# A change to a kernel

A Trainium2 kernel in Tile for eight cores. Each change is traced through the code before it is run; then its result is given, and at the end why.

## The inputs

From the reference program:

~~~python
D_MODEL = 1024
BATCH = 1
SEQ = 1024
DEPTH = 1
A_GROUPS = 4
A_GROUP_CH = 128
A_CHUNK = 128
A_WIDTH = A_GROUPS * A_GROUP_CH
B_HEADS = 4
B_HEAD_DIM = 128
B_CONV = 4
B_CHUNK = 64
B_WIDTH = B_HEADS * B_HEAD_DIM
C_PATTERNS = ((128, 1), (512, 4), (2048, 16))
C_GROUPS = 3
C_HEADS = 4
C_HEAD_DIM = 128
C_BLOCK = 128
C_WIDTH = C_HEADS * C_HEAD_DIM
C_QK_W = C_GROUPS * C_WIDTH
REL_BUCKETS = 32
REL_MAX_DIST = 2048
N_BRANCH = 3
BRANCH_W = 512
N_IN = 2 * A_WIDTH + 4 * B_WIDTH + 2 * B_HEADS + 2 * C_QK_W + C_WIDTH + N_BRANCH * D_MODEL
MOE_GROUPS = 4
MOE_EXPERTS_PER_GROUP = 8
MOE_EXPERTS = MOE_GROUPS * MOE_EXPERTS_PER_GROUP
MOE_TOPK = 2
MOE_FF = 512
MOE_BLOCK = 128
EPS = 1e-6
kernel_name = 'hybrid_gated_parallel_mixers_hier_moe'
~~~

The reference program's inputs, by name, type and shape, before any split over the cores:

~~~text
x: bfloat16 [1, 1024, 1024]
norm_mix_g: bfloat16 [1, 1024]
w_in: bfloat16 [1, 1024, 9736]
a_ln_g: bfloat16 [1, 512]
a_ln_b: bfloat16 [1, 512]
a_w_s: bfloat16 [1, 4, 128, 128]
a_b_s: bfloat16 [1, 4, 128]
b_conv_w: bfloat16 [1, 4, 1536]
b_a_log: bfloat16 [1, 4]
b_dt_bias: bfloat16 [1, 4]
b_norm_g: bfloat16 [1, 128]
rel_bias: bfloat16 [32, 12]
w_branch: bfloat16 [1, 3, 512, 1024]
w_out: bfloat16 [1, 1024, 1024]
norm_ffn_g: bfloat16 [1, 1024]
w_group: bfloat16 [1, 1024, 4]
w_expert: bfloat16 [1, 1024, 32]
w1: bfloat16 [1, 32, 1024, 512]
w3: bfloat16 [1, 32, 1024, 512]
w2: bfloat16 [1, 32, 512, 1024]
final_norm_g: bfloat16 [1024]
~~~

## The kernel

This version passes the check below. Parts that the changes do not touch are left out, as marked.

~~~python
import math
import ml_dtypes
import numpy as np
import concourse.bass as bass
from concourse import mybir
from concourse.libnrt import PhysicalAddress
from concourse.replica_groups import get_dma_mask_from_physical, logical_to_physical_core_id
F = mybir.dt.float32
BF = mybir.dt.bfloat16
H = mybir.dt.float16
FR = mybir.dt.float32r
A = mybir.ActivationFunctionType
OP = mybir.AluOpType
AX = mybir.AxisListType
RG = [list(range(8))]
NEG = -30000.0
BIG = 1.0e30
def input_shard_spec():
    r8 = ("core_a", "core_b", "hbm")
    return {
        "w1": (None, r8, None, None),
        "w3": (None, r8, None, None),
        "w2": (None, r8, None, None),
    }
def _route_to_rank0(arm):
    rank = arm.logical % 8
    dst = logical_to_physical_core_id(arm.logical - rank, arm.node_id_4)
    pa = PhysicalAddress.from_phys(dst, node_id=arm.node_id_4)
    mask = get_dma_mask_from_physical(arm.pa.phys, dst)
    while bin(mask).count("1") > 8:
        mask &= mask - 1
    assert bin(mask).count("1") == 8 and pa.rid == arm.pa.rid
    return rank, {"pid": pa.pnc, "routing_id": pa.rid, "dma_engine_mask": mask}
def _bucket(dist):
    n = np.maximum(dist, 0)
    large = 16 + (np.log(np.maximum(n, 1) / 16) / math.log(2048 / 16) * 16).astype(np.int32)
    large = np.minimum(large, 31)
    return np.where(n < 16, n, large).astype(np.int32)
# ... lines 39 to 60 left out
def _consts():
    i = np.arange(128)
    same = (i[:, None] // 64) == (i[None, :] // 64)
    ident = np.eye(128)
# ... lines 65 to 70 left out
    rows = [
# ... lines 72 to 74 left out
        np.tile(i[None, :] + 1, (128, 1)),
# ... lines 76 to 84 left out
NCON = 11
RB0 = 60 * 1024
RC0 = RB0 + 76 * 1024
NBYTES = {F: 4, BF: 2, H: 2, FR: 4, mybir.dt.int32: 4}
class Region:
    def __init__(self, pool, base):
        self.pool, self.top, self.tags = pool, base, {}
    def reserve(self, key, size, bufs=1):
        self.tags[key] = [self.top, size, bufs, 0]
        self.top += size * bufs
    def tile(self, shape, dt, name=None, tag=None, bufs=1, size=None):
        n = NBYTES[dt]
        for d in shape[1:]:
            n *= d
        key = tag or name
        if key not in self.tags:
            slot = (max(n, size or 0) + 63) // 64 * 64
            self.tags[key] = [self.top, slot, bufs, 0]
            self.top += slot * bufs
        ent = self.tags[key]
        base, slot, bufs, cnt = ent
        assert n <= slot, (name, n, slot)
        ent[3] += 1
        return self.pool.tile(shape, dt, name=name, tag="%s_%d" % (key, cnt), offset=base + cnt % bufs * slot)
# ... lines 109 to 111 left out
def kernel(tc, ins, outs):
    nc = tc.nc
    V, S, G, T, Y = nc.vector, nc.scalar, nc.gpsimd, nc.tensor, nc.sync
# ... lines 115 to 141 left out
    scr = nc.dram_tensor("bias_scr", [4, 128, 640], BF)
    def mm(o, l, r, start=True, stop=True, chk=False):
        return T.matmul(o, l, r, start=start, stop=stop, skip_group_check=chk)
    def rsqrt_col(dst, src, eps):
        G.tensor_scalar(dst, src, eps, None, OP.add)
        n = dst.shape[0]
        G.tensor_tensor(dst, dst, neghalf[:n, 0:1].to_broadcast(list(dst.shape)), OP.pow)
    from contextlib import ExitStack
    with ExitStack() as es:
        p0 = es.enter_context(tc.sbuf_pool(name="p0", bufs=1))
        ps = [es.enter_context(tc.psum_pool(name="ps", bufs=1))]
        def pj(shape=(128, 512), dt=F, name="pj"):
            return ps[0].tile(list(shape), dt, tag="pj", bufs=3, name=name)
        def sm(shape=(128, 512), dt=F, name="sm"):
            return ps[0].tile(list(shape), dt, tag="sm", bufs=3, name=name)
        def ga(shape=(128, 512), dt=F, name="ga"):
            return ps[0].tile(list(shape), dt, tag="ga", bufs=2, name=name)
        pm_ = es.enter_context(tc.sbuf_pool(name="pm", bufs=1))
        pA = Region(pm_, 0)
        hc = pA.tile([128, 8, 1024], H, tag="hc", name="hc")
# ... lines 162 to 168 left out
        xB = [p1.tile([128, 1024], BF, name="xB%d" % n, tag="s%d" % n) for n in range(4)]
        for n in range(4):
            Y.dma_start(out=xB[n][:], in_=x[bass.ds(pp * 512 + n * 128, 128), :])
        identb = p0.tile([128, 128], BF, name="identb")
        S.dma_start(out=identb[:], in_=idb_d[:])
        xh = p1.tile([16, 1024], BF, tag="sa2", name="xh")
        S.dma_start(out=xh[:], in_=x[bass.ds(spid % 2 * 496, 16), :])
        con = p0.tile([128, NC0, 128], F, name="con")
        Y.dma_start(out=con[:, 0, :], in_=con_d[:][:, 0, :])
        gm = p0.tile([128, 8], BF, name="gm")
        Y.dma_start(out=gm[:], in_=ins["norm_mix_g"][0].rearrange("(k p) -> p k", p=128))
        per = p0.tile([128, 4], F, name="per")
        Y.dma_start(out=per[:], in_=per_d[:][bass.ds(pid, 1)].rearrange("o a b -> (o a) b"))
        cnm = p1.tile([128, NCON - NC0, 128], F, name="cnm")
        wB = p1.tile([128, 4, 8, 128], BF, tag="wB", name="wB")
        wBv = w_in[:, 1024:3072].rearrange("(k p) (j h c) -> p j k h c", p=128, j=4, h=4)
        wba8 = p1.tile([128, 8, 8], BF, name="wba8")
        def load_wB(j):
            Y.dma_start(
                out=wB[:, j], in_=wBv[:, j, :, bass.ds(hh, 1), :].rearrange("p k o c -> p k (o c)")
            )
        load_wB(1)
        load_wB(0)
        Y.dma_start(out=wba8[:], in_=w_in[:, 3072:3080].rearrange("(k p) c -> p k c", p=128))
        cwb = p1.tile([128, 3, 4], BF, name="cwb")
        cwv = ins["b_conv_w"][0].rearrange("q (j h c) -> c j h q", j=3, h=4)
        def load_cw(j):
            Y.dma_start(out=cwb[:, j, :], in_=cwv[:, j, bass.ds(hh, 1), :].rearrange("c o q -> c (o q)"))
# ... lines 197 to 200 left out
        Y.dma_start(out=cnm[:], in_=con_d[:][:, NC0:NCON, :])
        sc8 = p0.tile([128, 2, 4], BF, name="sc8")
        Y.dma_start(out=sc8[:, 0, :], in_=ins["b_a_log"][0:1, :].to_broadcast([128, 4]))
        Y.dma_start(out=sc8[:, 1, :], in_=ins["b_dt_bias"][0:1, :].to_broadcast([128, 4]))
        load_wB(3)
        Y.dma_start(out=con[:, 1:NC0, :], in_=con_d[:][:, 1:NC0, :])
        ngb = p0.tile([128, 1], BF, name="ngb")
        Y.dma_start(out=ngb[:], in_=ins["b_norm_g"][0].rearrange("(p o) -> p o", o=1))
        wCb = pA.tile([128, 4, 8, 128], BF, tag="wst", bufs=4, name="wCb")
        wCa = pA.tile([128, 4, 8, 128], BF, tag="wst", bufs=4, name="wCa")
        wvu = [pA.tile([128, 8, 512], BF, tag="wst", bufs=4, name="wvu%d" % q) for q in range(2)]
# ... lines 212 to 214 left out
        def ld_C(j):
            src = wCv[:, :, bass.ds(hh, 1), :] if j == 6 else wCq[:, j, :, bass.ds(hh, 1), :]
            return Y.dma_start(out=wC[j], in_=src.rearrange("p k o c -> p k (o c)"))
        for j in (6, 3, 4):
            lastw = ld_C(j)
        def load_wC():
            grd0 = p0.tile([1, 16], H, name="grd0")
            with tc.issue_after(lastw.ins):
                g_ = Y.dma_start(out=grd0[:], in_=ohn[0:1, 0, 0:16])
            with tc.issue_after(g_.ins):
                for j in (5, 0, 1, 2):
                    l_ = ld_C(j)
            for q, c0 in enumerate((512, 0)):
                with tc.issue_after(l_.ins):
                    l_ = Y.dma_start(out=wvu[q][:], in_=w_in[:, c0:c0 + 512].rearrange("(k p) c -> p k c", p=128))
        yd = [nc.dram_tensor("yd%d" % q, [1152, 512], BF) for q in range(2)]
        hd = nc.dram_tensor("h2_all", [1024, 1024], BF)
        rbb = pc.tile([32, 12], BF, name="rbb")
        Y.dma_start(out=rbb[:], in_=ins["rel_bias"][:, :])
        btab = pc.tile([33, 4, 640], BF, tag="lg", bufs=2, name="btab", size=5632)
        Y.dma_start(out=btab[:].rearrange("p a c -> p (a c)"), in_=bt_d[:][bass.ds(pp, 1)].rearrange("o a b -> (o a) b"))
        neghalf = p0.tile([128, 1], F, name="neghalf")
        V.memset(neghalf[:], -0.5)
        epst = p0.tile([128, 1], F, name="epst")
        V.memset(epst[:], 4e-6)
        ident = con[:, C_ID, :]
        gmf = p0.tile([128, 8], F, name="gmf")
        V.tensor_copy(gmf[:], gm[:])
        onesf = p0.tile([128, 128], F, name="onesf")
        G.memset(onesf[:], 1.0)
        onesr = p0.tile([128, 128], FR, name="onesr")
# ... lines 246 to 248 left out
        hi = p1.tile([128, 8, 528], BF, tag="hi", name="hi")
        lo = p1.tile([128, 8, 528], BF, tag="lo", name="lo")
        ss5 = p0.tile([128, 5], F, name="ss5")
        V.memset(ss5[:], 1.0)
        jnk = [p1.tile([128, 1024], BF, name="jnk%d" % q, tag="sq", bufs=2) for q in range(2)]
        pxt = [t(shape=(128, 2, 512), dt=BF, name="pxt") for t in (pj, pj, pj, sm)]
        def stat(n):
            if n % 2:
                V.tensor_tensor_reduce(
                    out=jnk[1][:], in0=xB[n][:], in1=xB[n][:], scale=1.0 / 1024, scalar=0.0,
                    op0=OP.mult, op1=OP.add, accum_out=ss5[:, n:n + 1],
                )
            else:
                S.activation(jnk[0][:], xB[n][:], A.Square, scale=1.0 / 32, accum_out=ss5[:, n:n + 1])
# ... lines 263 to 280 left out
        rs5 = p0.tile([128, 5], F, name="rs5")
        G.tensor_tensor(rs5[:], ss5[:], neghalf[:, 0:1].to_broadcast([128, 5]), OP.pow)
        ssh = p0.tile([16, 1], F, name="ssh")
# ... lines 284 to 287 left out
        rsb = p1.tile([128, 528], F, name="rsb")
# ... lines 289 to 292 left out
        ohi = pc.tile([128, 8, 128], BF, name="ohi")
        olo = pc.tile([128, 8, 128], BF, name="olo")
        ohn = pc.tile([128, 8, 128], H, name="ohn")
# ... lines 296 to 301 left out
        phs = p1.tile([128, 8, 16], F, tag="xh", name="phs")
# ... lines 303 to 305 left out
        rso = p0.tile([128, 2], F, name="rso")
# ... lines 307 to 316 left out
        cw = p1.tile([128, 3, 4], F, name="cw")
        with tc.issue_after(anc.ins):
            V.tensor_copy(cw[:, 0:2], cwb[:, 0:2])
        wba = p1.tile([128, 8, 2], BF, name="wba")
# ... lines 321 to 325 left out
        ab = p0.tile([128, 2], F, name="ab")
# ... lines 327 to 329 left out
        silu2 = p1.tile([128, 3, 512], F, name="silu2")
        zs = p1.tile([128, 512], F, name="zs")
        def b_proj(js, ps_):
            prs_ = [ps_(name="pr") for j in js]
            for k in range(8):
                for j, pr in zip(js, prs_):
                    mm(pr[:], wB[:, j, k, :], hi[:, k, 16:528], k == 0, False)
                    mm(pr[:], wB[:, j, k, :], lo[:, k, 16:528], False, k == 7)
            return prs_
        def b_conv(j, pr):
# ... lines 340 to 343 left out
            raw = p1.tile([128, 528], F, tag="raw", bufs=2, name="raw")
# ... lines 345 to 350 left out
            acc = p1.tile([128, 512], F, tag="acc", bufs=2, name="acc")
# ... lines 352 to 356 left out
            th = p1.tile([128, 512], F, tag="th", bufs=2, name="th")
# ... lines 358 to 369 left out
        pbs = p1.tile([128, 4, 2], F, name="pbs")
        V.tensor_tensor(pbs[:], pba[:], rs5[:, 0:4].unsqueeze(2).to_broadcast([128, 4, 2]), OP.mult)
        sp = p1.tile([128, 4], F, name="sp")
        S.activation(sp[:], pbs[:, :, 1], A.Softplus, bias=ab[:, 1:2])
        ea = p1.tile([128, 1], F, name="ea")
        S.activation(ea[:], ab[:, 0:1], A.Exp)
        gg = p1.tile([128, 4], F, name="gg")
        V.tensor_scalar(gg[:], sp[:], ea[:], -1.0, OP.mult, OP.mult)
        be = p1.tile([128, 4], F, name="be")
# ... lines 379 to 383 left out
        for j in (1, 0):
            sq = p1.tile([128, 512], FR, tag="sq", bufs=2, name="sq")
# ... lines 386 to 388 left out
            rts[j] = p1.tile([128, 512], F, tag="rt", bufs=2, name="rt")
# ... lines 390 to 399 left out
        kT = silu2[:, 1, :]
        def blk(ap, n):
            return ap[:, n * 128:(n + 1) * 128]
        pgc = sm((128, 2, 4), name="pgc")
        mm(pgc[:, 0, :], cnm[:, C_U, :], gg[:])
        mm(pgc[:, 1, :], cnm[:, C_SAME, :], gg[:])
        gc = p1.tile([128, 4], F, name="gc")
        V.tensor_copy(gc[:], pgc[:, 0, :])
        ed = p1.tile([128, 4], F, name="ed")
        V.tensor_tensor(ed[:], pgc[:, 1, :], gc[:], OP.subtract)
        S.activation(ed[:], ed[:], A.Exp)
        egc = p1.tile([128, 4], F, name="egc")
# ... lines 412 to 415 left out
        DT = p1.tile([128, 512], F, tag="raw", bufs=2, name="DT")
        DN = p1.tile([128, 512], F, tag="raw", bufs=2, name="DN")
# ... lines 418 to 422 left out
        qd = p1.tile([128, 512], F, tag="sa2", name="qd")
# ... lines 424 to 428 left out
        egl = p1.tile([128, 8], F, name="egl")
# ... lines 430 to 433 left out
        L = p1.tile([128, 512], F, tag="s0", name="L")
        for n in range(4):
            lastL = V.scalar_tensor_tensor(blk(L, n), blk(pkk, n), be[:, n:n + 1], blk(DN, n), OP.mult, OP.mult)
        LT = p1.tile([128, 512], F, tag="s1", name="LT")
# ... lines 438 to 444 left out
        at = p1.tile([128, 512], F, tag="th", bufs=2, name="at")
        V.scalar_tensor_tensor(at[:], pkq[:], 128.0 ** -0.5, DT[:], OP.mult, OP.mult)
        def v4(ap):
            return ap.rearrange("p (n c) -> p n c", n=4)
        bdb = cnm[:, C_BD:C_BD + 1, :].to_broadcast([128, 4, 128])
        id4 = con[:, C_ID:C_ID + 1, :].to_broadcast([128, 4, 128])
        X = p1.tile([128, 512], H, tag="s2", name="X")
        XT = p1.tile([128, 512], H, tag="s3", name="XT")
        V.tensor_tensor(v4(X[:]), v4(L[:]), bdb, OP.mult)
        V.tensor_tensor(v4(XT[:]), v4(LT[:]), bdb, OP.mult)
        NN = p1.tile([128, 512], H, name="NN")
        G.tensor_tensor(NN[:], L[:], X[:], OP.subtract)
        R = p1.tile([128, 512], H, tag="acc", bufs=2, name="R")
        V.tensor_tensor(v4(R[:]), id4, v4(XT[:]), OP.subtract)
        def sqmm(l, r, name):
            p = sm(name=name)
            for n in range(4):
                mm(blk(p, n), blk(l, n), blk(r, n))
            return p
        def h16(tag, name):
            return p1.tile([128, 512], H, tag=tag, bufs=2, name=name)
        Xp, XTp = X, XT
        for rnd in range(3):
# ... lines 468 to 475 left out
            Rn = p1.tile([128, 512], H, tag="acc", bufs=2, name="Rn")
            V.tensor_tensor(Rn[:], R[:], prr[:], OP.add)
            R = Rn
# ... lines 479 to 482 left out
        QT = h16("XTn", "QT")
        S.activation(QT[:], pq1[:], A.Copy)
        pq0 = sqmm(R, NN, "pq0")
        Q = h16("Xn", "Q")
# ... lines 487 to 490 left out
        ZT = h16("Xn", "ZT")
# ... lines 492 to 499 left out
        th = p1.tile([128, 512], F, tag="sq", bufs=2, name="thz")
# ... lines 501 to 504 left out
        ng = p1.tile([128, 1], F, name="ng")
# ... lines 506 to 513 left out
        big1 = p1.tile([128, 2, 4, 256], F, tag="hi", name="big1")
        big2 = p1.tile([128, 2, 4, 256], F, tag="lo", name="big2")
        big3 = p1.tile([128, 2, 8, 128], F, tag="wB", name="big3")
# ... lines 517 to 519 left out
        bh = p1.tile([128, 4], F, name="bh")
        V.tensor_scalar(bh[:], be[:], 0.5, None, OP.mult)
        bg = p1.tile([128, 4], F, name="bg")
# ... lines 523 to 528 left out
        def pairs(lhs, rhs_, out_):
            for half in range(2):
                py = sm((128, 2, 256), name="py")
                for q in range(2):
                    n = half * 2 + q
                    mm(py[:, q, :], blk(lhs, n), rhs_[:, n, :])
                out_(slice(half * 2, half * 2 + 2), py)
        rh16 = p1.tile([128, 4, 256], H, tag="rt", bufs=2, name="rh16")
        yy16 = p1.tile([128, 4, 256], H, tag="rt", bufs=2, name="yy16")
        V.tensor_copy(rh16[:, 0:2], rhs[:, 0:2])
        G.tensor_copy(rh16[:, 2:4], rhs[:, 2:4])
        def to16(hs, py):
            (S.activation(yy16[:, hs, :], py[:], A.Copy) if hs.start else V.tensor_copy(yy16[:, hs, :], py[:]))
        def first(hs, py):
            V.tensor_copy(ya_[:, hs, :], py[:])
            G.tensor_tensor(y0[:, hs, :], rhs[:, hs, :], ya_[:, hs, :], OP.subtract)
        def resid(hs, py):
            V.tensor_tensor(rh16[:, hs, :], y0[:, hs, :], py[:], OP.subtract)
        def correct(hs, py):
            V.tensor_tensor(ya_[:, hs, :], ya_[:, hs, :], py[:], OP.add)
# ... lines 549 to 565 left out
        st = p1.tile([128, 9, 128], F, tag="silu2", name="st")
        gp = p1.tile([128, 8, 128], F, tag="hi", name="gp")
        gq = p1.tile([128, 512], F, tag="raw", bufs=2, name="gq")
# ... lines 569 to 599 left out
        osb = p1.tile([128, 512], F, tag="acc", bufs=2, name="osb")
        with tc.issue_after(pre_op2.ins):
            S.activation(osb[:], po[:], A.Copy)
        sq = p1.tile([128, 512], FR, tag="sq", bufs=2, name="sqo")
# ... lines 604 to 607 left out
        rt = p1.tile([128, 512], F, tag="raw", bufs=2, name="rto")
        eps6 = p0.tile([128, 1], F, name="eps6")
# ... lines 610 to 613 left out
        ysnd = p1.tile([128, 4, 2, 256], H, tag="wB", name="ysnd")
        for s_ in range(2):
            S.activation(ysnd[:, :, s_, 0:128], v4(osb[:]), A.Copy)
            ysop = V.tensor_tensor(ysnd[:, :, s_, 128:256], v4(osb[:]), ysnd[:, :, s_, 0:128], OP.subtract)
        yrb = p0.tile([128, 8, 256], H, name="yrb")
# ... lines 619 to 626 left out
        def toks(k, other, s0=0, s1=2, h0=0, h1=4):
            q_ = (1 - tq) if other else tq
            return hcv[:, s0:s1, h0:h1, k, :, bass.ds(q_, 1)].rearrange("p s h i o -> p s h (i o)")
        def ew(t, src):
            return Y.dma_start(out=t[:], in_=src.rearrange("(k p) c -> p k c", p=128))
        lastd = None
        def after(fn):
            nonlocal lastd
            if lastd is None:
                lastd = fn()
                return
            with tc.issue_after(lastd.ins):
                lastd = fn()
        wgt = [None] * 6
        def ld_g(j):
            def f():
                wgt[j] = pA.tile([128, 8, 512], BF, tag="wst", bufs=4, name="wg%d" % j)
                return ew(wgt[j], w_in[:, 6664 + j * 512:7176 + j * 512])
            return f
        rbf = pc.tile([33, 3], BF, name="rbf")
# ... lines 647 to 651 left out
        brow = pc.tile([128, 4, 640], BF, tag="lg", bufs=2, name="brow")
# ... lines 653 to 657 left out
        bias = pc.tile([128, 1408], BF, name="bias")
        def ld_bias():
            after(lambda: Y.dma_start(out=scr[:, :, :].rearrange("a p c -> p a c"), in_=brow[:]))
            for a, (lo_, wd, o0) in enumerate(((256, 256, 0), (256, 256, 256), (128, 384, 512), (0, 512, 896))):
                sk = scr[a].rearrange("p c -> (p c)")[127:127 + 128 * 639].rearrange("(i w) -> i w", w=639)
                after(lambda: Y.dma_start(out=bias[:, o0:o0 + wd], in_=sk[:, lo_:lo_ + wd]))
        qTc = pc.tile([128, 3, 512], BF, name="qTc")
        kTc = pc.tile([128, 2048], BF, name="kTc")
        vt = pc.tile([128, 8, 128], BF, name="vt")
        vT = pc.tile([128, 2, 512], BF, name="vT")
# ... lines 668 to 670 left out
        kx = pm_.tile([128, 8, 512], BF, name="kx", offset=pA.top)
        vx = pm_.tile([128, 8, 512], BF, name="vx", offset=pbase)
        def c_proj(dst, wi, sc_):
            pq = pj(name="pq")
            for k in range(8):
                mm(pq[:], wC[wi][:, k, :], toks(k, 0), k == 0, k == 7)
            return S.activation(dst, pq[:], A.Copy, scale=sc_)
        c_proj(vT[:, 0, :], 6, 1.0)
        c_proj(kTc[:, 0:512], 3, 1.0)
        with tc.collective(replica_groups=RG, shared_outs=[vx[:], kx[:]], sems=2, stream="c") as cc:
# ... lines 681 to 683 left out
            ]
            cc.wait_inc(cc.sems[0], incs[0], acquire=[vx[:]])
            cc.wait_inc(cc.sems[1], incs[1], acquire=[kx[:]])
        for dst, wi, sc_ in (
            (kTc[:, 1024:1536], 4, 1.0), (kTc[:, 1536:2048], 5, 1.0),
# ... lines 689 to 702 left out
        ycs = p0.tile([128, 8, 64], BF, name="ycs")
        def att_logits(b):
# ... lines 705 to 718 left out
            lg = pc.tile([128, 1408], F, tag="lg", bufs=2, name="lg")
            mx = pc.tile([128, 4], F, tag="mx", bufs=2, name="mx")
# ... lines 721 to 732 left out
        def att_soft(b, m0, m1, w0, w1_, w2_, lg, mx, secs):
            nm = pc.tile([128, 1], F, tag="nm", bufs=2, name="nm")
            V.tensor_reduce(nm[:], mx[:], AX.X, OP.max)
            V.tensor_scalar(nm[:], nm[:], -1.0, None, OP.mult)
            P = pc.tile([128, 1408], BF, tag="P", bufs=2, name="P")
            dn = pc.tile([128, 4], F, tag="dn", bufs=2, name="dn")
            for si, (o0, wd, pin) in enumerate(secs):
                S.activation(P[:, o0:o0 + wd], lg[:, o0:o0 + wd], A.Exp, bias=nm[:], accum_out=dn[:, si:si + 1])
            rd = pc.tile([128, 1], F, tag="rd", bufs=2, name="rd")
            V.tensor_reduce(rd[:], dn[:], AX.X, OP.add)
            V.reciprocal(rd[:], rd[:])
            Pn = pc.tile([128, 6, 128], BF, tag="Pn", bufs=2, name="Pn")
# ... lines 745 to 750 left out
        def att_out(b, m0, Pn):
            slots = [(m, m) for m in range(b + 1)] + [(4 + m - m0, 4 + m) for m in range(m0, b + 1)]
            ptp = pj((128, 6, 128), BF, name="ptp")
            PT = pc.tile([128, 6, 128], BF, tag="PT", bufs=2, name="PT")
# ... lines 755 to 772 left out
        ycr = p0.tile([128, 8, 64], BF, name="ycr")
# ... lines 774 to 777 left out
        lng = pc.tile([128, 2, 512], BF, name="lng")
        Y.dma_start(out=lng[:, 0, :], in_=ins["a_ln_g"][0:1, :].to_broadcast([128, 512]))
        Y.dma_start(out=lng[:, 1, :], in_=ins["a_ln_b"][0:1, :].to_broadcast([128, 512]))
        wsb = pc.tile([128, 4, 128], BF, name="wsb")
        Y.dma_start(out=wsb[:], in_=ins["a_w_s"][0].rearrange("g t s -> t g s"))
        bsb = pc.tile([128, 4], BF, name="bsb")
        Y.dma_start(out=bsb[:], in_=ins["a_b_s"][0].rearrange("g t -> t g"))
        def lo_pass(p, lhs, src, k0, last):
            for q in range(4):
                mm(p, lhs[:, k0 + q, :], src[:, q, :], False, last and q == 3)
        def own_proj(c0, name, w=None, single=False):
            p = ga(name=name)
            if single:
                for k in range(8):
                    mm(p[:], ohn[:, k, :], w[:, k, :], k == 0, k == 7)
                return p
            for k in range(8):
                mm(p[:], ohi[:, k, :], w[:, k, :], k == 0, False)
            for q in range(2):
                lo_pass(p[:], olo, w[:, 4 * q:4 * q + 4, :], 4 * q, q == 1)
            return p
        bsf = pc.tile([128, 4], F, name="bsf")
# ... lines 800 to 802 left out
        vv = pc.tile([128, 512], F, name="vv")
        S.activation(vv[:], pvv[:], A.Gelu_apprx_tanh, scale=rso[:, 0:1])
        puu = own_proj(0, "puu", wvu[1])
        uu = pc.tile([128, 512], F, name="uu")
        S.activation(uu[:], puu[:], A.Gelu_apprx_tanh, scale=rso[:, 0:1])
        bst = pc.tile([128, 6], F, name="bst")
        V.bn_stats(bst[:], vv[:])
        mv = pc.tile([128, 2], F, name="mv")
        V.bn_aggr(mv[:], bst[:])
        rsv = pc.tile([128, 1], F, name="rsv")
# ... lines 813 to 816 left out
        gt = pA.tile([128, 3, 1024], F, tag="gt", name="gt")
        zt = p0.tile([128, 256], BF, name="zt")
        G.memset(zt[:], 0.0)
        def zero(q):
            return lambda: Y.dma_start(
                out=yd[q][:, :].rearrange("(p k) f -> p (k f)", p=128).rearrange("p (k f) -> p k f", f=256),
                in_=zt[:].unsqueeze(1).to_broadcast([128, 18, 256]),
            )
        pw = Region(pm_, RB0)
        hcx = Region(pm_, 0)
        w1s, w3s, w2s = [None] * 4, [None] * 4, [None] * 4
        for t_, nm_, e_ in (
            (w1s, "w1", 0), (w3s, "w3", 0), (w1s, "w1", 1), (w3s, "w3", 1), (w2s, "w2", 0), (w2s, "w2", 1),
            (w1s, "w1", 2), (w3s, "w3", 2), (w2s, "w2", 2), (w1s, "w1", 3), (w3s, "w3", 3), (w2s, "w2", 3),
        ):
            t_[e_] = (hcx if e_ == 0 and nm_ != "w2" else pw).tile(
                [128, 4, 1024] if nm_ == "w2" else [128, 8, 512], BF, name="%ss%d" % (nm_, e_)
            )
        def ld_e(t, nm, e):
            return lambda: ew(t[e], ins[nm][0, e])
        def ld_wbr(b):
            def f():
                wbrt[b] = pA.tile([128, 4, 1024], BF, tag="wst", bufs=4, name="wbr%d" % b)
                return ew(wbrt[b], ins["w_branch"][0, b])
            return f
# ... lines 842 to 858 left out
        def gate(j):
            ge = ExitStack()
            if j >= 1:
                ge.enter_context(tc.issue_after(pomm.ins))
            pg = own_proj(6664 + j * 512, "pg", wgt[j], single=j >= 4)
            ge.close()
            with tc.issue_after(rtx.ins):
             S.activation(
                gt[:, j // 2, (j % 2) * 512:(j % 2 + 1) * 512], pg[:], A.Tanh, scale=0.5 if j >= 4 else rso[:, 1:2]
            )
# ... lines 869 to 873 left out
        wsT = pc.tile([128, 4, 128], F, name="wsT")
# ... lines 875 to 884 left out
        yah = p0.tile([128, 4, 128], H, name="yah")
        yal = p0.tile([128, 4, 128], H, name="yal")
# ... lines 887 to 890 left out
        wbrA = wbrt[0]
        for hf in range(2):
            cs = slice(hf * 512, (hf + 1) * 512)
            bra = ga(name="bra")
            for k in range(4):
                mm(bra[:], yah[:, k, :], wbrA[:, k, cs], k == 0, False)
            lo_pass(bra[:], yal, wbrA[:, :, cs], 0, True)
            V.scalar_tensor_tensor(gt[:, 0, cs], gt[:, 0, cs], 1.0, bra[:], OP.add, OP.mult)
        pl = Region(pm_, pw.top)
        gfb = pl.tile([128, 1024], BF, name="gfb")
        gob = pl.tile([128, 1024], BF, name="gob")
        wr = pl.tile([128, 8, 36], BF, name="wr")
        xo = pl.tile([128, 1024], BF, name="xo")
        rc = pl.tile([128, 8, 4, 3], H, name="rc")
        c2 = p0.tile([128, 2], F, name="c2")
        Y.dma_start(out=c2[:], in_=c2_d[:])
        gfc = p0.tile([128, 8], BF, name="gfc")
        Y.dma_start(out=gfc[:], in_=ins["norm_ffn_g"][0].rearrange("(k p) -> p k", p=128))
        wos = [None, None]
        def ld_wos(b):
            def f():
                wos[b] = pA.tile([128, 4, 1024], BF, tag="wst", bufs=4, name="wos%d" % b)
                return ew(wos[b], ins["w_out"][0, b * 512:(b + 1) * 512])
            return f
        after(ld_wos(0))
        after(ld_wos(1))
        wbr = wbrt
        after(lambda: Y.dma_start(out=xo[:], in_=x[bass.ds((pp * 4 + hh) * 128, 128), :]))
        after(lambda: Y.dma_start(out=wr[:, :, 0:4], in_=ins["w_group"][0].rearrange("(k p) c -> p k c", p=128)))
        after(lambda: Y.dma_start(out=wr[:, :, 4:36], in_=ins["w_expert"][0].rearrange("(k p) c -> p k c", p=128)))
        after(lambda: Y.dma_start(out=gfb[:], in_=ins["norm_ffn_g"][0:1, :].to_broadcast([128, 1024])))
        after(lambda: Y.dma_start(out=rc[:], in_=rc_d[:]))
        after(lambda: Y.dma_start(out=gob[:], in_=ins["final_norm_g"].rearrange("(o d) -> o d", o=1).to_broadcast([128, 1024])))
        for nm, t, e in (("w2", w2s, 0), ("w2", w2s, 1), ("w1", w1s, 2)):
            after(ld_e(t, nm, e))
        yc = pl.tile([128, 4, 128], BF, tag="hd", bufs=4, name="yc")
        for q in range(2):
# ... lines 928 to 930 left out
            )
        for hf in range(2):
            cs = slice(hf * 512, (hf + 1) * 512)
            brc = ga(name="brc")
# ... lines 935 to 938 left out
        yb = pl.tile([128, 4, 256], H, tag="xT", bufs=2, name="yb")
# ... lines 940 to 943 left out
        mh = pl.tile([128, 8, 128], H, tag="xT", bufs=2, name="mh")
        ml = pl.tile([128, 8, 128], H, name="ml")
        for hf in range(2):
# ... lines 947 to 959 left out
        x2 = pl.tile([128, 1024], F, name="x2")
        h2T = pl.tile([128, 8, 128], F, name="h2T")
        jk = pl.tile([128, 1024], BF, tag="th_", name="jk")
        xg = pl.tile([128, 1024], F, name="xg")
        ss2 = p0.tile([128, 2], F, name="ss2")
        for hf in range(2):
# ... lines 966 to 979 left out
        rs2 = p0.tile([128, 1], F, name="rs2")
        V.tensor_scalar(rs2[:], ss2[:, 0:1], ss2[:, 1:2], 1e-6, OP.add, OP.add)
        G.tensor_tensor(rs2[:], rs2[:], neghalf[:], OP.pow)
        h2b = pl.tile([128, 1024], BF, name="h2b")
        S.activation(h2b[:, 0:512], xg[:, 0:512], A.Copy, scale=rs2[:])
        V.tensor_scalar(h2b[:, 512:1024], xg[:, 512:1024], rs2[:], None, OP.mult)
        wrf = pl.tile([128, 8, 36], F, name="wrf")
# ... lines 987 to 990 left out
        gmx = p0.tile([128, 1], F, name="gmx")
        V.tensor_reduce(gmx[:], plg[:, 0:4], AX.X, OP.max)
        oh = p0.tile([128, 4], F, name="oh")
        V.tensor_scalar(oh[:], plg[:, 0:4], gmx[:], None, OP.is_equal)
        sel4 = p0.tile([128, 4, 8], F, name="sel4")
# ... lines 996 to 998 left out
        sel = p0.tile([128, 8], F, name="sel")
        V.tensor_reduce(sel[:], sel4[:].rearrange("p g e -> p e g"), AX.X, OP.add)
        t8 = p0.tile([128, 8], F, name="t8")
        V.max(t8[:], sel[:])
        ngx = p0.tile([128, 2], F, name="ngx")
        V.tensor_scalar(ngx[:, 0:1], gmx[:], rs2[:], -1.0, OP.mult, OP.mult)
        V.tensor_scalar(ngx[:, 1:2], t8[:, 0:1], rs2[:], -1.0, OP.mult, OP.mult)
        eg = p0.tile([128, 4], F, name="eg")
        den = p0.tile([128, 1], F, name="den")
        S.activation(eg[:], plg[:, 0:4], A.Exp, scale=rs2[:], bias=ngx[:, 0:1], accum_out=den[:])
        e8 = p0.tile([128, 8], F, name="e8")
        S.activation(e8[:], sel[:], A.Exp, scale=rs2[:], bias=ngx[:, 1:2])
        g8 = p0.tile([128, 8], F, name="g8")
        V.scalar_tensor_tensor(g8[:], sel[:], t8[:, 1:2], e8[:], OP.is_ge, OP.mult)
        dd2 = p0.tile([128, 1], F, name="dd2")
# ... lines 1014 to 1016 left out
        gw = p0.tile([128, 4, 8], F, name="gw")
# ... lines 1018 to 1021 left out
        gall = pl.tile([128, 8, 32], F, tag="hd", bufs=4, name="gall")
        hdv = hd[:, :].rearrange("(r p) f -> p r f", p=128)
        with tc.collective(replica_groups=RG, shared_outs=[hd[:, :], gall[:]], sems=3) as cc:
# ... lines 1025 to 1030 left out
            i2 = cc.remote_dma_broadcast_einops(
                hdv[:, :, 512:1024], h2b[:, 512:1024], remote_sem=cc.sems[2], repeat="R p f -> S p R f"
            )
            cc.wait_inc(cc.sems[1], i1, acquire=[gall[:]])
            cc.wait_inc(cc.sems[0], i0, acquire=[hd[:, :]])
            cc.wait_inc(cc.sems[2], i2, acquire=[hd[:, :]])
        tri16 = p0.tile([128, 2, 128], BF, name="tri16")
        with tc.issue_after(lastL.ins):
            V.tensor_copy(tri16[:], con[:, C_TRI:C_TRI + 2, :])
        itx = pl.tile([128, 128, 8], H, name="itx")
        G.tensor_copy(itx[:], con[:, C_IOTA, :].unsqueeze(2).to_broadcast([128, 128, 8]))
        gmy = gall[:, :, bass.ds(vpid * 4, 4)]
        msk = p0.tile([128, 4, 8], BF, name="msk")
        V.tensor_scalar(msk[:], gmy.rearrange("p j e -> p e j"), 0.0, None, OP.is_gt)
        pcu = ga((128, 4, 8), name="pcu")
        mm(pcu[:], tri16[:, 0, :], msk[:], True, False)
        for d in range(1, 8):
            mm(pcu[:, :, d:8], tri16[:, 1, :], msk[:, :, 0:8 - d], False, d == 7)
        pos = p0.tile([128, 4, 8], H, name="pos")
        V.scalar_tensor_tensor(pos[:], pcu[:], 1.0, msk[:], OP.add, OP.mult)
        V.tensor_copy(rc[:, :, :, 2], gmy)
        pct = ga((128, 4), name="pct")
        for j in range(8):
            mm(pct[:], tri16[:, 1, :], msk[:, :, j], j == 0, j == 7)
        mxc = p0.tile([128, 1], F, name="mxc")
        mxi = p0.tile([128, 1], mybir.dt.int32, name="mxi")
        Sm = pA.tile([128, 4, 128, 8], H, tag="wst", bufs=4, name="Sm")
        def gather(e, q=None):
            V.tensor_tensor(Sm[:, e], itx[:], pos[:, e:e + 1, :].to_broadcast([128, 128, 8]), OP.is_equal)
            psl = sm((128, 3), name="psl")
            for j in range(8):
                mm(psl[:], Sm[:, e, :, j], rc[:, j, e, :], j == 0, j == 7)
            gii = p0.tile([128, 2], mybir.dt.int32, tag="gii", bufs=4, name="gii")
            V.tensor_copy(gii[:, 0:1], psl[:, 0:1])
            dum = p0.tile([128, 1], F, tag="dum", bufs=4, name="dum")
            V.tensor_scalar(dum[:], psl[:, 0:1], c2[:, 0:1], None, OP.add)
            V.scalar_tensor_tensor(gii[:, 1:2], psl[:, 1:2], c2[:, 1:2], dum[:], OP.mult, OP.add)
            slg = p0.tile([128, 1], F, tag="slg", bufs=4, name="slg")
            V.tensor_copy(slg[:], psl[:, 2:3])
            xe = pl.tile([128, 1024], BF, tag="xe", bufs=4, name="xe")
            G.indirect_dma_start(xe[:], None, hd[:, :], bass.IndirectOffsetOnAxis(ap=gii[:, 0:1], axis=0))
            return xe, gii, slg
        def hidden(e, xe):
            pst = sm((128, 8, 128), BF, name="pst")
            for k in range(8):
                T.transpose(pst[:, k, :], xe[:, k * 128:(k + 1) * 128], identb[:])
            xt_ = pl.tile([128, 8, 128], BF, tag="xT", bufs=2, name="xT")
            V.tensor_copy(xt_[:, 0:4], pst[:, 0:4])
            S.activation(xt_[:, 4:8], pst[:, 4:8], A.Copy)
            ph1, ph3 = pj((128, 4, 128), name="ph1"), pj((128, 4, 128), name="ph3")
            for ph_, w in ((ph1, w1s[e]), (ph3, w3s[e])):
                for f in range(4):
                    fs = slice(f * 128, (f + 1) * 128)
                    for k in range(8):
                        mm(ph_[:, f, :], w[:, k, fs], xt_[:, k, :], k == 0, k == 7)
            th_ = pl.tile([128, 4, 128], F, tag="th_", name="th_")
            S.activation(th_[:], ph1[:], A.Tanh, scale=0.5)
            V.scalar_tensor_tensor(th_[:], th_[:], 1.0, ph1[:], OP.add, OP.mult)
            hd_ = pl.tile([128, 4, 128], BF, tag="hd", bufs=4, name="hd")
            V.scalar_tensor_tensor(hd_[:], th_[:], 0.5, ph3[:], OP.mult, OP.mult)
            return hd_
        def outp(e, hd_, gii, slg, q):
            py_ = ga(name="py_")
            for f in range(4):
                mm(py_[:], hd_[:, f, :], w2s[e][:, f, q * 512:(q + 1) * 512], f == 0, f == 3)
            ye = pl.tile([128, 512], BF, tag="ye", bufs=4, name="ye")
            S.activation(ye[:], py_[:], A.Copy, scale=slg[:])
            G.indirect_dma_start(
                yd[q][:, :], bass.IndirectOffsetOnAxis(ap=gii[:, 1:2], axis=0), ye[:], None, compute_op=OP.add
            )
        gs_ = [gather(e) for e in range(4)]
        grd = p0.tile([1, 16], BF, name="grd")
        after(lambda: Y.dma_start(out=grd[:], in_=gs_[3][0][0:1, 0:16]))
        for nm, t, e in (("w3", w3s, 2), ("w2", w2s, 2), ("w1", w1s, 3), ("w3", w3s, 3), ("w2", w2s, 3)):
            after(ld_e(t, nm, e))
        V.tensor_reduce(mxc[:], pct[:], AX.X, OP.max)
        V.tensor_copy(mxi[:], mxc[:])
        cnt = nc.values_load(mxi[0:1, 0:1], min_val=0, max_val=1024)
        hds = []
        for e in range(4):
            hds.append(hidden(e, gs_[e][0]))
            for q in range(2):
                outp(e, hds[e], gs_[e][1], gs_[e][2], q)
        def more(rd_):
            with tc.If(cnt > 128 * rd_):
                V.tensor_scalar(pos[:], pos[:], -128.0, None, OP.add)
                for e in range(4):
                    xe, gii, slg = gather(e)
                    h_ = hidden(e, xe)
                    for q in range(2):
                        outp(e, h_, gii, slg, q)
                if rd_ < 7:
                    more(rd_ + 1)
        more(1)
        yin = [pA.tile([128, 8, 512], BF, tag="wst", bufs=4, name="yin%d" % q) for q in range(2)]
        with tc.collective(replica_groups=RG, shared_outs=[yin[0][:], yin[1][:]], sems=2) as cc:
            incs = [
                cc.remote_dma_broadcast_einops(
                    yin[q][:], yd[q][0:1024, :].rearrange("(s p) f -> p s f", p=128), remote_sem=cc.sems[q],
                    rearrange="R p S f -> S p R f",
# ... lines 1131 to 1133 left out
            for q in range(2):
                cc.wait_inc(cc.sems[q], incs[q], acquire=[yin[q][:]])
        oall = [pA.tile([128, 8, 512], BF, name="oall%d" % q, tag="wst", bufs=4) for q in range(2)]
        for q in range(2):
            V.memset(oall[q][:], 0.0)
        ssf = p0.tile([128, 2], F, name="ssf")
        of = [pl.tile([128, 512], BF, tag="ye", bufs=4, name="of%d" % q) for q in range(2)]
        for hf in range(2):
            cs = slice(hf * 512, (hf + 1) * 512)
            pf = pj(name="pf")
            for r in range(8):
                mm(pf[:], identb[:], yin[hf][:, r, :], r == 0, r == 7)
            V.tensor_tensor(x2[:, cs], x2[:, cs], pf[:], OP.add)
            S.activation(of[hf][:], x2[:, cs], A.Square, scale=1.0 / 32, accum_out=ssf[:, hf:hf + 1])
        rsf = p0.tile([128, 1], F, name="rsf")
        V.tensor_scalar(rsf[:], ssf[:, 0:1], ssf[:, 1:2], 1e-6, OP.add, OP.add)
        G.tensor_tensor(rsf[:], rsf[:], neghalf[:], OP.pow)
        for q in range(2):
            cs = slice(q * 512, (q + 1) * 512)
            V.scalar_tensor_tensor(of[q][:], x2[:, cs], rsf[:], gob[:, cs], OP.mult, OP.mult)
        with tc.collective(replica_groups=RG, shared_outs=[oall[0][:], oall[1][:]], sems=2) as cc:
            for arm in tc.SwitchCoreId([mybir.EngineType.Pool], n=128):
                rank, to = _route_to_rank0(arm)
                for q in range(2):
                    cc.remote_dma(oall[q][:, rank, :], of[q][:], remote_sem=cc.sems[q], **to)
                if rank == 0:
                    for q in range(2):
                        cc.wait_inc(cc.sems[q], 64, acquire=[oall[q][:]])
        for q in range(2):
            for s_ in range(2):
                Y.dma_start(
                    out=out[s_ * 512:(s_ + 1) * 512, q * 512:(q + 1) * 512].rearrange("(h p) d -> p h d", p=128),
                    in_=oall[q][:].rearrange("p (h s) d -> p s h d", s=2)[:, s_],
                )
~~~

## The check

Each version is built for the chip and then run in the instruction-level simulator with its race detector on. The run must end, and the outputs must be finite and agree with the reference within bounds. A version can fail by a data race, a semaphore race, a deadlock, NaN or inf, wrong values, a read of memory that it has not written, or a refusal by the build. The simulator fills memory that was never written with NaN and refuses most reads of bytes that still belong to an earlier tile. Tile gives a tile its slot at its first write; tiles of one tag take their slots in the order in which the code first writes them, while other ready work may be reordered; a deadlock over slots is found when the kernel is built. The race detector takes semaphore waits and drains, with what follows from them, as order. Queue order serves between TensorE's matmuls and transposes, except in the row-tile case below; on another engine it does not order a compute instruction's write after an earlier compute instruction's read, whatever the distance. It also counts as data races, when nothing orders them, two engines on one PSUM bank and 32-partition quadrant, reads included; two matmuls from different row tiles of one tiling mode into one bank and quadrant; and two Pool instructions in which different Q7 cores both read or both write the same 16 partitions, the cores being counted from each operand's start partition. A wait on an engine's compute instruction covers its earlier compute instructions. Most reads of SBUF or PSUM bytes last written under another tensor's name are refused, padding included.

## Change 1, to the kernel above

~~~diff
--- before.py
+++ after.py
@@ -227,7 +227,7 @@
             for q, c0 in enumerate((512, 0)):
                 with tc.issue_after(l_.ins):
                     l_ = Y.dma_start(out=wvu[q][:], in_=w_in[:, c0:c0 + 512].rearrange("(k p) c -> p k c", p=128))
-        yd = [nc.dram_tensor("yd%d" % q, [1152, 512], BF) for q in range(2)]
+        yd = nc.dram_tensor("yd", [1152, 1024], BF)
         hd = nc.dram_tensor("h2_all", [1024, 1024], BF)
         rbb = pc.tile([32, 12], BF, name="rbb")
         Y.dma_start(out=rbb[:], in_=ins["rel_bias"][:, :])
@@ -819,8 +819,8 @@
         G.memset(zt[:], 0.0)
         def zero(q):
             return lambda: Y.dma_start(
-                out=yd[q][:, :].rearrange("(p k) f -> p (k f)", p=128).rearrange("p (k f) -> p k f", f=256),
-                in_=zt[:].unsqueeze(1).to_broadcast([128, 18, 256]),
+                out=yd[q * 576:(q + 1) * 576, :].rearrange("(p k) f -> p (k f)", p=64).rearrange("p (k f) -> p k f", f=256),
+                in_=zt[:64].unsqueeze(1).to_broadcast([64, 36, 256]),
             )
         pw = Region(pm_, RB0)
         hcx = Region(pm_, 0)
@@ -898,7 +898,9 @@
             V.scalar_tensor_tensor(gt[:, 0, cs], gt[:, 0, cs], 1.0, bra[:], OP.add, OP.mult)
         pl = Region(pm_, pw.top)
         gfb = pl.tile([128, 1024], BF, name="gfb")
-        gob = pl.tile([128, 1024], BF, name="gob")
+        gob = pl.tile([128, 512], BF, name="gob")
+        esel = pl.tile([128, 2, 2, 64, 2], F, name="esel")
+        pair = pl.tile([128, 64, 2], F, name="pair")
         wr = pl.tile([128, 8, 36], BF, name="wr")
         xo = pl.tile([128, 1024], BF, name="xo")
         rc = pl.tile([128, 8, 4, 3], H, name="rc")
@@ -920,7 +922,12 @@
         after(lambda: Y.dma_start(out=wr[:, :, 4:36], in_=ins["w_expert"][0].rearrange("(k p) c -> p k c", p=128)))
         after(lambda: Y.dma_start(out=gfb[:], in_=ins["norm_ffn_g"][0:1, :].to_broadcast([128, 1024])))
         after(lambda: Y.dma_start(out=rc[:], in_=rc_d[:]))
-        after(lambda: Y.dma_start(out=gob[:], in_=ins["final_norm_g"].rearrange("(o d) -> o d", o=1).to_broadcast([128, 1024])))
+        after(
+            lambda: Y.dma_start(
+                out=gob[:],
+                in_=ins["final_norm_g"].rearrange("(o c f) -> o c f", o=1, c=2).to_broadcast([64, 2, 512]),
+            )
+        )
         for nm, t, e in (("w2", w2s, 0), ("w2", w2s, 1), ("w1", w1s, 2)):
             after(ld_e(t, nm, e))
         yc = pl.tile([128, 4, 128], BF, tag="hd", bufs=4, name="yc")
@@ -1038,6 +1045,13 @@
         with tc.issue_after(lastL.ins):
             V.tensor_copy(tri16[:], con[:, C_TRI:C_TRI + 2, :])
         itx = pl.tile([128, 128, 8], H, name="itx")
+        G.memset(esel[:], 0.0)
+        for h_ in range(2):
+            for c_ in range(2):
+                G.tensor_copy(esel[:, h_, c_, :, c_], ident[:, h_ * 64:(h_ + 1) * 64])
+        idp = ident.rearrange("p (t c) -> p t c", c=2)
+        for c_ in range(2):
+            G.tensor_tensor(pair[:, :, c_], idp[:, :, 0], idp[:, :, 1], OP.add)
         G.tensor_copy(itx[:], con[:, C_IOTA, :].unsqueeze(2).to_broadcast([128, 128, 8]))
         gmy = gall[:, :, bass.ds(vpid * 4, 4)]
         msk = p0.tile([128, 4, 8], BF, name="msk")
@@ -1055,19 +1069,20 @@
         mxc = p0.tile([128, 1], F, name="mxc")
         mxi = p0.tile([128, 1], mybir.dt.int32, name="mxi")
         Sm = pA.tile([128, 4, 128, 8], H, tag="wst", bufs=4, name="Sm")
-        def gather(e, q=None):
-            V.tensor_tensor(Sm[:, e], itx[:], pos[:, e:e + 1, :].to_broadcast([128, 128, 8]), OP.is_equal)
+        def gather(e, q=None, o="", nb_=4):
+            q = pos[:, e:e + 1, :] if q is None else q
+            V.tensor_tensor(Sm[:, e], itx[:], q.to_broadcast([128, 128, 8]), OP.is_equal)
             psl = sm((128, 3), name="psl")
             for j in range(8):
                 mm(psl[:], Sm[:, e, :, j], rc[:, j, e, :], j == 0, j == 7)
-            gii = p0.tile([128, 2], mybir.dt.int32, tag="gii", bufs=4, name="gii")
+            gii = p0.tile([128, 2], mybir.dt.int32, tag="gii" + o, bufs=nb_, name="gii")
             V.tensor_copy(gii[:, 0:1], psl[:, 0:1])
-            dum = p0.tile([128, 1], F, tag="dum", bufs=4, name="dum")
+            dum = p0.tile([128, 1], F, tag="dum" + o, bufs=nb_, name="dum")
             V.tensor_scalar(dum[:], psl[:, 0:1], c2[:, 0:1], None, OP.add)
             V.scalar_tensor_tensor(gii[:, 1:2], psl[:, 1:2], c2[:, 1:2], dum[:], OP.mult, OP.add)
-            slg = p0.tile([128, 1], F, tag="slg", bufs=4, name="slg")
+            slg = p0.tile([128, 1], F, tag="slg" + o, bufs=nb_, name="slg")
             V.tensor_copy(slg[:], psl[:, 2:3])
-            xe = pl.tile([128, 1024], BF, tag="xe", bufs=4, name="xe")
+            xe = pl.tile([128, 1024], BF, tag="xe" + o, bufs=nb_, name="xe")
             G.indirect_dma_start(xe[:], None, hd[:, :], bass.IndirectOffsetOnAxis(ap=gii[:, 0:1], axis=0))
             return xe, gii, slg
         def hidden(e, xe):
@@ -1089,14 +1104,19 @@
             hd_ = pl.tile([128, 4, 128], BF, tag="hd", bufs=4, name="hd")
             V.scalar_tensor_tensor(hd_[:], th_[:], 0.5, ph3[:], OP.mult, OP.mult)
             return hd_
-        def outp(e, hd_, gii, slg, q):
-            py_ = ga(name="py_")
-            for f in range(4):
-                mm(py_[:], hd_[:, f, :], w2s[e][:, f, q * 512:(q + 1) * 512], f == 0, f == 3)
-            ye = pl.tile([128, 512], BF, tag="ye", bufs=4, name="ye")
-            S.activation(ye[:], py_[:], A.Copy, scale=slg[:])
+        def outp(e, hd_, gii, slg):
+            ye = pl.tile([128, 1024], BF, tag="ye", bufs=2, name="ye")
+            for q in range(2):
+                qs_ = slice(q * 512, (q + 1) * 512)
+                py_ = ga(name="py_")
+                for f in range(4):
+                    mm(py_[:], hd_[:, f, :], w2s[e][:, f, qs_], f == 0, f == 3)
+                if q:
+                    V.tensor_scalar(ye[:, qs_], py_[:], slg[:], None, OP.mult)
+                else:
+                    S.activation(ye[:, qs_], py_[:], A.Copy, scale=slg[:])
             G.indirect_dma_start(
-                yd[q][:, :], bass.IndirectOffsetOnAxis(ap=gii[:, 1:2], axis=0), ye[:], None, compute_op=OP.add
+                yd[:, :], bass.IndirectOffsetOnAxis(ap=gii[:, 1:2], axis=0), ye[:], None, compute_op=OP.add
             )
         gs_ = [gather(e) for e in range(4)]
         grd = p0.tile([1, 16], BF, name="grd")
@@ -1106,28 +1126,24 @@
         V.tensor_reduce(mxc[:], pct[:], AX.X, OP.max)
         V.tensor_copy(mxi[:], mxc[:])
         cnt = nc.values_load(mxi[0:1, 0:1], min_val=0, max_val=1024)
-        hds = []
-        for e in range(4):
-            hds.append(hidden(e, gs_[e][0]))
-            for q in range(2):
-                outp(e, hds[e], gs_[e][1], gs_[e][2], q)
         def more(rd_):
             with tc.If(cnt > 128 * rd_):
-                V.tensor_scalar(pos[:], pos[:], -128.0, None, OP.add)
                 for e in range(4):
-                    xe, gii, slg = gather(e)
-                    h_ = hidden(e, xe)
-                    for q in range(2):
-                        outp(e, h_, gii, slg, q)
+                    V.tensor_scalar(posr[:], pos[:, e], -128.0 * rd_, None, OP.add)
+                    xe, gii, slg = gather(e, posr[:].unsqueeze(1), "o", 1)
+                    outp(e, hidden(e, xe), gii, slg)
                 if rd_ < 7:
                     more(rd_ + 1)
+        posr = p0.tile([128, 8], H, name="posr")
         more(1)
+        for e in range(4):
+            outp(e, hidden(e, gs_[e][0]), gs_[e][1], gs_[e][2])
         yin = [pA.tile([128, 8, 512], BF, tag="wst", bufs=4, name="yin%d" % q) for q in range(2)]
+        ydv = yd[0:1024, :].rearrange("t (c f) -> (t c) f", c=2).rearrange("(s h p) f -> h p s f", h=2, p=128)
         with tc.collective(replica_groups=RG, shared_outs=[yin[0][:], yin[1][:]], sems=2) as cc:
             incs = [
                 cc.remote_dma_broadcast_einops(
-                    yin[q][:], yd[q][0:1024, :].rearrange("(s p) f -> p s f", p=128), remote_sem=cc.sems[q],
-                    rearrange="R p S f -> S p R f",
+                    yin[q][:], ydv[q], remote_sem=cc.sems[q], rearrange="R p S f -> S p R f"
                 )
                 for q in range(2)
             ]
@@ -1136,21 +1152,23 @@
         oall = [pA.tile([128, 8, 512], BF, name="oall%d" % q, tag="wst", bufs=4) for q in range(2)]
         for q in range(2):
             V.memset(oall[q][:], 0.0)
-        ssf = p0.tile([128, 2], F, name="ssf")
-        of = [pl.tile([128, 512], BF, tag="ye", bufs=4, name="of%d" % q) for q in range(2)]
-        for hf in range(2):
-            cs = slice(hf * 512, (hf + 1) * 512)
-            pf = pj(name="pf")
+        of = [pl.tile([128, 512], BF, name="of%d" % q) for q in range(2)]
+        pfs = [pj(name="pf") for q in range(2)]
+        for q in range(2):
+            for c in range(2):
+                mm(pfs[q][:], esel[:, q, c].rearrange("p t c -> p (t c)"), x2[:, c * 512:(c + 1) * 512], c == 0, False)
+        for q in range(2):
+            pf = pfs[q]
             for r in range(8):
-                mm(pf[:], identb[:], yin[hf][:, r, :], r == 0, r == 7)
-            V.tensor_tensor(x2[:, cs], x2[:, cs], pf[:], OP.add)
-            S.activation(of[hf][:], x2[:, cs], A.Square, scale=1.0 / 32, accum_out=ssf[:, hf:hf + 1])
-        rsf = p0.tile([128, 1], F, name="rsf")
-        V.tensor_scalar(rsf[:], ssf[:, 0:1], ssf[:, 1:2], 1e-6, OP.add, OP.add)
-        G.tensor_tensor(rsf[:], rsf[:], neghalf[:], OP.pow)
-        for q in range(2):
-            cs = slice(q * 512, (q + 1) * 512)
-            V.scalar_tensor_tensor(of[q][:], x2[:, cs], rsf[:], gob[:, cs], OP.mult, OP.mult)
+                mm(pf[:], identb[:], yin[q][:, r, :], False, r == 7)
+            ssf = p0.tile([128, 1], F, name="ssf%d" % q)
+            S.activation(of[q][:], pf[:], A.Square, scale=1.0 / 32, accum_out=ssf[:])
+            pss = sm((128, 1), name="pss")
+            mm(pss[:], pair[:].rearrange("p t c -> p (t c)"), ssf[:])
+            rsf = p0.tile([128, 1], F, name="rsf%d" % q)
+            V.tensor_scalar(rsf[:], pss[:], 1e-6, None, OP.add)
+            G.tensor_tensor(rsf[:], rsf[:], neghalf[:], OP.pow)
+            V.scalar_tensor_tensor(of[q][:], pf[:], rsf[:], gob[:], OP.mult, OP.mult)
         with tc.collective(replica_groups=RG, shared_outs=[oall[0][:], oall[1][:]], sems=2) as cc:
             for arm in tc.SwitchCoreId([mybir.EngineType.Pool], n=128):
                 rank, to = _route_to_rank0(arm)
@@ -1162,6 +1180,7 @@
         for q in range(2):
             for s_ in range(2):
                 Y.dma_start(
-                    out=out[s_ * 512:(s_ + 1) * 512, q * 512:(q + 1) * 512].rearrange("(h p) d -> p h d", p=128),
-                    in_=oall[q][:].rearrange("p (h s) d -> p s h d", s=2)[:, s_],
+                    out=out[s_ * 512:(s_ + 1) * 512, :].rearrange("t (c f) -> (t c) f", c=2).rearrange(
+                        "(r h p) f -> h p r f", h=2, p=128)[q],
+                    in_=oall[q][:].rearrange("p (r s) f -> p s r f", s=2)[:, s_],
                 )
~~~

### Trace

1. The diff, hunk by hunk.
- `yd`: two [1152, 512] DRAM tensors become one [1152, 1024].
- `zero(q)`: writes rows `q*576:(q+1)*576` from `zt[:64]`.
- Region `pl`: `gob` halves to [128, 512]; `esel` [128,2,2,64,2] F and `pair` [128,64,2] F are added, which shifts the later tags.
- `gob` load: the source becomes [64, 2, 512].
- Pool work after the `hd` collective: memset and four copies for `esel`, two adds for `pair`.
- `gather`: optional position operand, tag suffix and buffer count.
- `outp`: both column halves go in one `ye` (tag bufs 2), with one accumulating DMA.
- `more` runs before the main four experts, through `posr` and the suffix `o`.
- `ydv`: new view as the source of the `yin` broadcast.
- Tail: residual added in PSUM through `esel`, mean through `pair`, `of` tiles under their own keys.
- Output DMA: new views of `out` and `oall`.

2. Zeroing. 576 rows of 1024 are 589824 elements; over 64 partitions that is 9216 = 36*256. `zt[:64].unsqueeze(1).to_broadcast([64, 36, 256])` has that shape. q=0 covers rows 0 to 575, q=1 rows 576 to 1151. The callers of `zero` are unseen, but q in 0, 1 still serves. Every row of `yd` is covered.

3. Space, in bytes per partition. `pw` starts at 61440 and holds ten 8192-byte tiles, so `pl` starts at 143360. The new `pl`: gfb 2048, gob 1024, esel 2048, pair 512, wr 576, xo 2048, rc 192 make 8448; hd 4096 gives 12544; xT 4096, ml 2048, x2 4096, h2T 4096 give 26880; th_ 2048, xg 4096, h2b 2048, wrf 1152 give 36224; itx 2048, xe 8192, ye 4096, xeo 2048, of0 and of1 2048 give 54656. The end is 198016.
Printed `p0` tiles: with `NC0` taken as 4 (it is not printed) the larger ones sum to 12928 (yrb 4096, con 2048, ycs, ycr, yah and yal 1024 each, the rest small). Small tiles at 32 bytes: 31 singles are 992, gii/dum/slg 384, ssf/rsf 128, the three `o` tags and `posr` 128, so 14560. The sum is 212576 against about 212992 usable by the Trainium skill's page on SBUF. It fits by a few hundred bytes on the printed lines, but unseen tiles could break it. This is a real risk that the text cannot settle.

4. Does the `gob` load match? `rearrange("(o c f) -> o c f", o=1, c=2)` gives [1,2,512], broadcast to [64,2,512]: 65536 elements, as many as [128,512]. Order: element (t, c, f) falls on partition 2t+c, column f. That is what the tail needs. The two shapes differ though, while every printed plain DMA in the old code has equal shapes. Whether the builder compares shapes or only counts is not shown, and the Trainium skill does not say. The destination steps partitions only in dim 0, so the hardware form is legal. Left as a build risk.

5. Pool building of `esel` and `pair`. `G.memset(esel[:], 0.0)` writes all 512 elements before any copy. The copies write `esel[:, h_, c_, :, c_]`, [128,64] with step 2, from `ident[:, h_*64:...]`, an SBUF view of `con`. Result: esel[k,h,c,t,c'] is 1 when k = 64h+t and c' = c. `idp[:, :, 0] + idp[:, :, 1]` is 1 when k//2 = t, put in both columns of `pair`. All operands start at partition 0, so each Q7 core meets only its own 16 partitions. The memset names four free dims, contiguous, which collapse to one run or fit a four-pair pattern. The earlier tiles under these bytes belong to the C phase, whose uses precede this in the code, and Tile orders the overlap.

6. `more` before the main experts: are the first-round values still alive? `gs_` holds four `xe`, `gii`, `slg` with bufs 4, and the overflow rounds use `xeo`, `giio`, `slgo`, `dumo`, so no main slot is taken. Rounds: before, `pos` was decremented in place; now `posr = pos[:, e] - 128*rd_`, with rd 1 giving -128, rd 4 giving -512, rd 7 giving -896. `pos` is never modified. All values are integers within 1024, exact in fp16; unselected entries are 0 and turn negative, never meeting an iota of 1 to 128. `posr` is assigned before `more(1)` is called. `posr[:].unsqueeze(1)` broadcasts [128,1,8] to [128,128,8].

7. Slots across the conditionals. `hd` tag: `yc` is count 1, `gall` count 2, then 28 overflow tiles, then the four main ones. `gall` is last read through `gmy` for `msk` and `rc`, before `gather`. Do the weight loads wait on something after the If? The `after(ld_e(...))` calls precede `more(1)` in the code and need only `gs_[3]`'s guard DMA and earlier releases. No cycle appears. `Sm[:, e]` is rewritten in a round only after the round-0 matmuls that read it, a tracked dependency on one tile.

8. `outp`. `ye` is [128,1024] BF; half 0 is written by ScalarE, half 1 by VectorE from a `ga` bank, with `slg[:]` a [P,1] F scalar: one PSUM input, legal. The single indirect DMA needs rows of 1024, matching `yd`. Indices in `gii[:, 1:2]` are as before, and dummy rows end at 1151. Successive accumulating DMAs now share one tensor, so Tile orders all of them, the zeroing included. An accumulate beside another access loses data by the skill's DMA page; the order on `yd` closes that.

9. `ydv`: yd[0:1024] becomes 2048 rows of 512, then (s h p) with s=8, h=2, p=128. For s=0, h=1, p=5: half-row 133, token 66, c=1. So h is a 64-token half and p = 2t+c. `ydv[q]` is [128,8,512], the same shape as before, and the rearrange string is unchanged.

10. Tail matmuls. `pfs` takes two of three `pj` banks. For q=1, c=0: output partition 2t gets x2[64+t, 0:512], odd partitions get 0; c=1 fills the odd ones. The group opens with c==0, and eight `identb` matmuls add `yin[q]` with `start=False`, ending at r=7. The two open groups sit in different banks, so `first_mm` of one cannot clear the other's bits. `pss` uses an `sm` bank. fp32 operands with fp32 PSUM output are used already in `pgc`. `x2` still holds the residual, its in-place update having been removed.

11. Norm. Square with scale 1/32 gives x²/1024 summed over 512 columns; `pair` adds both halves of a token, so `pss` is the mean. `rsf` goes V (PSUM read), then G pow in SBUF. The last V op reads `pf` from PSUM and `gob` from SBUF; ScalarE's earlier read of `pf` is ordered before through ssf, pss and rsf. The old `ssf`/`rsf` tiles are gone from every reader.

12. Output. out rows of one s_: 1024 half-rows as (r h p), r=4; `[q]` is [128,4,512]. `oall` (r s) takes slot 2r+s, tokens s*512+r*128, as the old (h s) did. Shapes match. `of[q]` is [128,512] as `remote_dma` expects, and `cc.wait_inc` at 64 is untouched.

13. Weighing. No race, deadlock or wrong index was found. Two build risks remain: the unequal shapes in the `gob` load and the thin SBUF margin. The riskiest new access is the permuted accumulation into `pfs`; the line `mm(pfs[q][:], esel[:, q, c]..., c == 0, False)` closes it by opening each group in its own bank. The forecast is a pass, with a build refusal as the alternative.

Verdict before the run: it passes the check (chance of passing: 70 in 100).

### Result

The version passed the check.

## Why change 1 passed

A near version deadlocked:

~~~text
concourse.bass_interp.DeadlockException: Deadlock detected!
Tile oall1_5593 (needed by I-5595, InstMemset from kernel.py::1154) is waiting for a slot of tag 'wst_19' of pool 'pm' (bufs=1); live tiles on the bytes of that tag's free slots: Sm_1684.
Tile gii_1805 (needed by I-1793, BassTileConditionalBlock from kernel.py::1130) is waiting for a slot of tag 'gii' (without tag= or offset=, a tile's tag is its name) of pool 'p0' (bufs=4); all of that tag's slots are held by gii_1695, gii_1716, gii_1737, gii_1758.
If the tiles on a line above must be live at the same time, raise bufs= for their tag or give some of them another tag.
[cut]
~~~

From that version to this one:

~~~diff
--- before.py
+++ after.py
@@ -1070,5 +1070,5 @@
         mxi = p0.tile([128, 1], mybir.dt.int32, name="mxi")
         Sm = pA.tile([128, 4, 128, 8], H, tag="wst", bufs=4, name="Sm")
-        def gather(e, q=None):
+        def gather(e, q=None, o="", nb_=4):
             q = pos[:, e:e + 1, :] if q is None else q
             V.tensor_tensor(Sm[:, e], itx[:], q.to_broadcast([128, 128, 8]), OP.is_equal)
@@ -1076,12 +1076,12 @@
             for j in range(8):
                 mm(psl[:], Sm[:, e, :, j], rc[:, j, e, :], j == 0, j == 7)
-            gii = p0.tile([128, 2], mybir.dt.int32, tag="gii", bufs=4, name="gii")
+            gii = p0.tile([128, 2], mybir.dt.int32, tag="gii" + o, bufs=nb_, name="gii")
             V.tensor_copy(gii[:, 0:1], psl[:, 0:1])
-            dum = p0.tile([128, 1], F, tag="dum", bufs=4, name="dum")
+            dum = p0.tile([128, 1], F, tag="dum" + o, bufs=nb_, name="dum")
             V.tensor_scalar(dum[:], psl[:, 0:1], c2[:, 0:1], None, OP.add)
             V.scalar_tensor_tensor(gii[:, 1:2], psl[:, 1:2], c2[:, 1:2], dum[:], OP.mult, OP.add)
-            slg = p0.tile([128, 1], F, tag="slg", bufs=4, name="slg")
+            slg = p0.tile([128, 1], F, tag="slg" + o, bufs=nb_, name="slg")
             V.tensor_copy(slg[:], psl[:, 2:3])
-            xe = pl.tile([128, 1024], BF, tag="xe", bufs=4, name="xe")
+            xe = pl.tile([128, 1024], BF, tag="xe" + o, bufs=nb_, name="xe")
             G.indirect_dma_start(xe[:], None, hd[:, :], bass.IndirectOffsetOnAxis(ap=gii[:, 0:1], axis=0))
             return xe, gii, slg
@@ -1131,5 +1131,5 @@
                 for e in range(4):
                     V.tensor_scalar(posr[:], pos[:, e], -128.0 * rd_, None, OP.add)
-                    xe, gii, slg = gather(e, posr[:].unsqueeze(1))
+                    xe, gii, slg = gather(e, posr[:].unsqueeze(1), "o", 1)
                     outp(e, hidden(e, xe), gii, slg)
                 if rd_ < 7:
~~~

The change moves `more(1)` ahead of the four main `outp` calls, so the `gii` tiles of `gs_`, whose column 0 `gather` has already read, still have a reader to come when the overflow block is scheduled. Each main `outp` reads `gii[:, 1:2]` in an accumulating DMA into `yd`. That DMA follows the block's own writes to `yd` in the code, so it likely cannot move ahead of them.

In the near version `gather` inside `tc.If` takes the same tag, `tag="gii", bufs=4`. The message states the result: `gii_1805`, needed by `I-1793` (`BassTileConditionalBlock`), waits while `gii_1695`, `gii_1716`, `gii_1737` and `gii_1758` hold all four slots. The block waits for slots that only instructions after it release. The `oall1_5593` line, waiting on `Sm_1684`, is likely a consequence, since the unscheduled block still uses `Sm`.

`gather(e, posr[:].unsqueeze(1), "o", 1)` prevents this: `gii`, `dum`, `slg` and `xe` get tags of their own. One buffer is enough, because each overflow expert is gathered and consumed by `outp` before the next. The kernel before the change shared the tags safely because its main `outp` calls stood before `more(1)`.

The rule, slots freed only after a tile's last use, is inferred from the message and the code.

On a chip. No chip run of this version is shown, and a pass in the simulator leaves that open.

The trace in hindsight. The forecast was right. Step 6 decided it: it asked whether the first-round values survive `more` and closed on the suffix `o`, the lines in which the near version differs. Step 7 followed with the other slots across the conditional. The recount of step 3 agrees: 198016 + 14560 = 212576, a few hundred bytes under about 208 KiB. The pass settles two open doubts: the kernel fits, and the build accepts the `gob` load from [64, 2, 512] into [128, 512]. Step 3 rested on a guessed `NC0` and on unseen tiles, and step 2 on unseen callers of `zero`.

To carry over. When a conditional block that allocates tiles is moved ahead of the last readers of earlier tiles, check each tag it shares with them: if those tiles fill all its `bufs` and their last readers cannot move ahead of the block, the block cannot start; cures are tags of its own, those last readers kept before the block, or, as the message also offers, enough more `bufs`.
